# A change to a kernel

A Trainium2 kernel in raw Bass. Each change is traced through the code before it is run; then its result is given, and at the end why.

## The inputs

From the reference program:

~~~python
D_MODEL = 1024
BATCH = 1
SEQ = 256
DEPTH = 2
HEAD_DIM = 64
Q_BLOCK = 128
ROPE_THETA = 10000.0
NORM_EPS = 1e-6
A_HEADS = 8
A_KV_HEADS = 2
IDX_HEADS = 4
IDX_DIM = 64
DSA_TOPK = 256
B_HEADS = 8
B_KV_HEADS = 2
SWA_WINDOW = 128
C_HEADS = 8
C_KV_HEADS = 2
CMP_STRIDE = 16
CMP_LEN = 2 * CMP_STRIDE
CMP_HIDDEN = 128
SLC_BLOCK = 64
SLC_TOPN = 16
NSA_WINDOW = 512
D_HEADS = 8
Q_LORA = 256
KV_LORA = 128
NOPE_DIM = 64
ROPE_DIM = 32
V_DIM = 64
N_EVEN = (DEPTH + 1) // 2
N_ODD = DEPTH // 2
AB_SPLITS = (A_HEADS * HEAD_DIM, A_KV_HEADS * HEAD_DIM, A_KV_HEADS * HEAD_DIM, IDX_HEADS * IDX_DIM, IDX_DIM, IDX_HEADS, A_HEADS * HEAD_DIM, B_HEADS * HEAD_DIM, B_KV_HEADS * HEAD_DIM, B_KV_HEADS * HEAD_DIM, B_HEADS * HEAD_DIM)
AB_COLS = sum(AB_SPLITS)
AB_WIDTH = (A_HEADS + B_HEADS) * HEAD_DIM
CD_SPLITS = (C_HEADS * HEAD_DIM,) + (C_KV_HEADS * HEAD_DIM,) * 6 + (C_HEADS * 3, C_HEADS * HEAD_DIM, Q_LORA, KV_LORA, ROPE_DIM, D_HEADS * V_DIM)
DEPTH_2 = 1
N_MOD = 6
def setup_inputs(seed=0):
    out = dict(first_inputs(seed))
    for name, value in second_inputs(seed + 1).items():
        if name != "x":
            out[name + "_2"] = value
    return out
def setup_inputs(seed=0):
    import zlib
    import numpy as np
    out = dict(_drawn_inputs(seed))
    spreads = {}
    factors = {'a_qk_norm': 8.0,
     'a_kidx_norm': 3.982,
     'b_qk_norm': 8.0,
     'b_sinks': 64.0,
     'cd_norm': 4.69,
     'c_q_norm': 8.0,
     'c_k_norm': 8.0,
     'c_cmp_pe': 4.367,
     'd_q_lat_norm': 8.0,
     'd_kv_lat_norm': 7.853,
     'd_nope_norm': 8.0,
     'd_rope_norm': 8.0,
     'norm1_g_2': 40.739,
     'lambda_q1_2': 8.0,
     'lambda_k1_2': 8.0,
     'lambda_q2_2': 3.318,
     'lambda_k2_2': 8.0,
     'subln_g_2': 200.0,
     'pool_scale_2': 4.389,
     'norm2_g_2': 24.718,
     'b_router_group_2': 44.443,
     'b_router_expert_2': 48.363,
     'final_g_2': 25.505}
    for name, (base, spread) in spreads.items():
        noise = np.random.default_rng([zlib.crc32(name.encode()), seed]).standard_normal(out[name].shape)
        drawn = base * np.exp(spread * noise) if base else spread * noise
        out[name] = jnp.asarray(drawn.astype(out[name].dtype))
    for name, factor in factors.items():
        out[name] = (out[name] * factor).astype(out[name].dtype)
    return out
~~~

## The kernel

This version passes the check below. Parts that the changes do not touch are left out, as marked.

~~~python
import math
from contextlib import ExitStack
import numpy as np
import concourse.bass as bass
from concourse import mybir
P = 128
D = 1024
SEQ = 256
NT = SEQ // P
KD = D // P
HD = 64
NEG = -1.0e30
REMOVED = -3.0e38
EPS = 1e-6
TOPK_ROUNDS = min(256, SEQ // 4) // 8
N_CMP = SEQ // 16 - 1
NE = 32
FC = 4
CAP = 64
SLOTS = 6
SLOT = 4096
LAMBDA_INIT = 0.8 - 0.6 * math.exp(-0.3 * 0)
PAIRS = [4 * g + j for j in range(4) for g in range(2)]
AB_ORDER = [*((f"qa{h}", 64 * h, 64) for h in PAIRS), *((f"qb{h}", 1604 + 64 * h, 64) for h in PAIRS),
# ... lines 25 to 27 left out
CD_ORDER = [*((f"qc{h}", 64 * h, 64) for h in PAIRS), ("ks", 768, 128), ("kw", 1024, 128), ("kr", 2200, 32),
# ... lines 29 to 31 left out
def columns(order):
    at, out = 0, {}
    for name, _, n in order:
        out[name] = at
        at += n
    return out, at
AB, AB_N = columns(AB_ORDER)
CD, CD_N = columns(CD_ORDER)
CONST_SIZES = [("ident", P), ("cos64", NT * 64), ("sin64", NT * 64), ("cos32", NT * 32), ("sin32", NT * 32),
               ("ccos", 64), ("csin", 64), ("cosE", NT * 16), ("sinE", NT * 16), ("causal", P), ("band", P),
               ("cmpmask", NT * 16), ("rank", 8), ("before", P), ("iota", CAP)]
SMALL_SIZES = [("ab_col", KD), ("cd_col", KD), ("qlat_col", 2), ("kvlat_col", 1), ("gain_ab", 5 * 64),
               ("gain_cd", 3 * 64), ("gain_kc", 64), ("gain_kr", 32), ("gain_dq", 96), ("gain_dk", 64),
               ("sinks", 8), ("pe", 32), ("subln", 128), ("pool_scale", 512), ("b_router", 36), ("lambdas", 256),
               ("c_col", KD)]
def offsets(sizes):
    at, out = 0, {}
    for name, n in sizes:
        out[name] = (at, n)
        at += n
    return out, at
CO, CO_N = offsets(CONST_SIZES)
SM, SM_N = offsets(SMALL_SIZES)
UNITS = ([("A", g, t) for t in range(NT) for g in range(2)] + [("B", g, t) for t in range(NT) for g in range(2)],
# ... lines 56 to 58 left out
ALL_UNITS = [u for part in UNITS for u in part]
U0 = [0, 8, 16, 20, 24]
def build(nc, x, ab_w, ab_out_w, cd_w, cmp_w1, cmp_w2, uq_w, ukv_w, cd_out_w, ada_w, ada_b, in_w, pool_mt, pool_w,
          router_w, out_w, norm_rows, gate_w, up_w, down_w, consts, smalls, out):
    F32, BF16, U8 = mybir.dt.float32, mybir.dt.bfloat16, mybir.dt.uint8
    ALU, ACT, AX = mybir.AluOpType, mybir.ActivationFunctionType, mybir.AxisListType
    ctx = ExitStack()
    with ctx:
        def sb(name, shape, dt=F32):
            return ctx.enter_context(nc.sbuf_tensor(name, shape, dt))
        made = {}
        stage_of, before_stage = {}, {}
        def stages(suffix, adds):
            at = 0
            for tag, n in adds:
                stage_of[tag + suffix], before_stage[tag + suffix] = "all" + suffix, at
                at += n
# ... lines 76 to 83 left out
        def upto(name, n):
            return sem(name), before_stage.get(name, 0) + n
        def sem(name):
            name = stage_of.get(name, name)
            if name not in made:
                made[name] = ctx.enter_context(nc.semaphore("s_" + name))
            return made[name]
        ring = [sb(f"ring{i}", [P, SLOT]) for i in range(SLOTS)]
        X = sb("X", [P, NT, D])
        hT = sb("hT", [P, KD, SEQ])
        Y = sb("Y", [P, NT, AB_N])
        MOD = sb("MOD", [P, 6, D])
        QT = sb("QT", [P, 16, SEQ])
        PB = sb("PB", [P, 2, 1024])
        PTB = sb("PTB", [P, 2, 2, 512])
        C = sb("C", [P, CO_N])
        SMB = sb("SMB", [P, SM_N])
# ... lines 101 to 123 left out
        WT = sb("WT", [P, NT, NE])
        bank = [ctx.enter_context(nc.psum_tensor(f"bank{i}", [P, 512], F32)) for i in range(8)]
        MK = sb("MK", [P, NT, NE])
        PM = sb("PM", [P, NT, NE])
        crowd = sb("crowd", [P, 1], mybir.dt.int32)
        zerob = sb("zerob", [P, 512], BF16)
        def const(name, rows=P):
            a, n = CO[name]
            return C[0:rows, a:a + n]
        def small(name, rows=P):
            a, n = SM[name]
            return SMB[0:rows, a:a + n]
# ... lines 136 to 142 left out
        yacc = [Y[:, t, D:2 * D] for t in range(NT)]
        hid = PTB[:, :, :, :].rearrange("p a b n -> p (a b n)")[:, 0:FC * SEQ].rearrange("p (c n) -> p c n", c=FC)
        sig = PB[:, :, :].rearrange("p a n -> p (a n)")[:, 0:FC * SEQ].rearrange("p (c n) -> p c n", c=FC)
        qt_flat = QT[:, :, :].rearrange("p a n -> p (a n)")
        def part(a, n, k=1):
            return qt_flat[:, a:a + n].rearrange("p (k n) -> p k n", k=k)
        XG = [part(512 * i, 512, KD) for i in range(2)]
        SIG = part(1024, FC * CAP, FC)
        HG = [part(1280 + 256 * i, FC * CAP, FC) for i in range(2)]
        SEL = [part(1792 + 128 * i, 128, NT) for i in range(2)]
        SW = part(2048, 256, NT)
        SWT = part(2304, 256, NT)
        YE = qt_flat[:, 2560:3584]
        ones = qt_flat[:, 3584:3712]
        chunks = []
        def rows(w, k):
            return w.rearrange("(p k) n -> p k n", k=k)
        def add_cols(tag, w, total, k=KD):
            for c in range(-(-total // 512)):
                n = min(512, total - 512 * c)
                chunks.append((f"{tag}{c}", [(0, k * n, k, rows(w, k)[:, :, 512 * c:512 * c + n])],
                               (f"{tag}_mm", 2 * c + 2)))
        def add_ada(lo, hi):
            for c in range(lo, hi):
                chunks.append((f"ada{c}", [(0, SLOT, KD, rows(ada_w, KD)[:, :, 512 * c:512 * c + 512])],
                               ("ada_mm", c + 1)))
# ... lines 169 to 183 left out
        NFRONT = len(chunks)
# ... lines 185 to 190 left out
        def weights(name):
            return ring[index[name] % SLOTS]
        def arrived(eng, name):
            i = index[name]
            eng.wait_ge(*upto(f"slot{i % SLOTS}", level[i]))
        def eslot(j):
            return (E0 + j) % SLOTS
        block = ctx.enter_context(nc.Block())
        def score_of(u, h):
            kind, g, t = ALL_UNITS[u]
            K = SEQ if (t or kind == "E") else P
            b = 2 * (u % 2)
            if K == P:
                return bank[b][:, h * P:(h + 1) * P]
            return bank[b + h // 2][:, (h % 2) * SEQ:(h % 2 + 1) * SEQ]
        @block.sync
        def _(sp):
            sp.dma_start(X[:, :, :], x.rearrange("(t p) n -> p t n", p=P)).then_inc(sem("ld_x"), 16)
            for i, (name, parts, _) in enumerate(chunks):
                if name == "abin1":
                    sp.dma_start(C[:, :], consts).then_inc(sem("ld_c"), 16)
                    sp.dma_start(SMB[:, :], smalls).then_inc(sem("ld_s"), 16)
                if i >= SLOTS:
                    s, n = chunks[i - SLOTS][2]
                    sp.wait_ge(*upto(s, n))
                for off, n, k, src in parts:
                    dst = ring[i % SLOTS][:, off:off + n].rearrange("p (k n) -> p k n", k=k)
                    sp.dma_start(dst, src).then_inc(sem(f"slot{i % SLOTS}"), 16)
                if name == "abin5":
                    sp.dma_start(mod_flat[:, 0:3072], ada_b[:, 0:3072]).then_inc(sem("ld_b"), 16)
                if name == "ada9":
                    sp.wait_ge(*upto("pv", U0[3]))
                    sp.dma_start(mod_flat[:, 3072:6144], ada_b[:, 3072:6144]).then_inc(sem("ld_b"), 16)
            srcs = [lambda e: gate_w[bass.ds(e, 1), :, :].rearrange("e (p k) f -> p (e k) f", k=KD),
                    lambda e: up_w[bass.ds(e, 1), :, :].rearrange("e (p k) f -> p (e k) f", k=KD),
                    lambda e: down_w[bass.ds(e, 1), :, :].rearrange("e (p c) n -> p (e c) n", c=FC)]
            def load_expert(j, e):
                k = KD if j % 3 < 2 else FC
                sp.dma_start(ring[eslot(j)][:, :].rearrange("p (k n) -> p k n", k=k), srcs[j % 3](e))\
                  .then_inc(sem(f"slot{eslot(j)}"), 16)
            for j in range(6):
                s, n = chunks[NFRONT - SLOTS + j][2]
                sp.wait_ge(*upto(s, n))
                load_expert(j, j // 3)
            sp.wait_ge(*upto("flag", 1))
            crowded = sp.value_load(crowd[0:1, 0:1], min_val=0, max_val=1)
            with sp.If(crowded == 0):
                with sp.Fori(1, NE // 2) as i:
                    for j in range(6):
                        sp.wait_ge(*upto("g_gu" if j % 3 < 2 else "g_down", i * 2 - 1 + j // 3))
                        load_expert(j, i * 2 + j // 3)
            with sp.Else():
                with sp.Fori(1, NE // 2) as i:
                    for j in range(6):
                        if j % 3 < 2:
                            sp.wait_ge(*upto("gu_mm", i * 8 - 4 + 4 * (j // 3)))
                        else:
                            sp.wait_ge(*upto("down_mm", i * 2 - 1 + (j // 3)))
                        load_expert(j, i * 2 + j // 3)
            sp.wait_ge(*upto("out", NT))
            sp.dma_start(out.rearrange("(t p) n -> p t n", p=P), X[:, :, :]).then_inc(sem("st"), 16)
            sp.wait_ge(*upto("st", 16))
        ROOTS = [("ab", 0, NT), ("abh0", 0, 21), ("abh1", 0, 21), ("cd", 0, NT), ("cdh0", 0, 15), ("cdh1", 0, 15),
                 ("kc", 0, 2), ("dh0", 0, 24), ("dh1", 0, 24), ("e1", 0, NT), ("esub", 0, 8), ("moe", 0, NT),
                 ("fin", 0, NT)]
        ROOT = {r[0]: i + 1 for i, r in enumerate(ROOTS)}
        @block.gpsimd
        def _(pool):
            pool.memset(mhalf[:, :], -0.5).then_inc(sem("half"), 1)
            pool.wait_ge(*upto("half", 1))
            for n, (name, a, k) in enumerate(ROOTS):
                r = N_CMP if name == "kc" else P
                pool.wait_ge(*upto("ms", n + 1))
                pool.tensor_tensor(rs[0:r, a:a + k], st2[0:r, a:a + k], mhalf[0:r, a:a + k], ALU.pow)\
                    .then_inc(sem("root"), 1)
        @block.scalar
        def _(act):
            def sumsq(src, dst, name, scratch):
                act.activation(scratch, src, ACT.Square, accum_out=dst).then_inc(sem(name), 1)
            def evac_T(tag, n, dst, cols=SEQ, col=None):
                for j in range(0, n, 2):
                    act.wait_ge(*upto(tag + "_T", j + 1))
                    if col is None:
                        act.activation(dst(j), bank[4 + j % 4][:, 0:cols(j)], ACT.Copy)\
                           .then_inc(sem(tag + "_Ta"), 1)
                    else:
                        act.activation(dst(j), bank[4 + j % 4][:, 0:cols(j)], ACT.Copy, scale=col(j))\
                           .then_inc(sem(tag + "_Ta"), 1)
            def evac_cols(tag, total, t=0):
                for c in range(-(-total // 512)):
                    n = min(512, total - 512 * c)
                    act.wait_ge(*upto(tag + "_mm", 2 * c + 1))
                    act.activation(Y[:, 0, 512 * c:512 * c + n], bank[(2 * c) % 4][:, 0:n], ACT.Copy)\
                       .then_inc(sem(tag + "_Pa"), 1)
            def norm_rows_of_x(name):
                for t in range(NT):
                    sumsq(X[:, t, :], st[:, t:t + 1], name + "_ss", Y[:, t, 0:D])
            exps = [0]
            def exp_unit(u):
                kind, g, t = ALL_UNITS[u]
                K = SEQ if (t or kind == "E") else P
# ... lines 292 to 301 left out
            def evac_PT(u):
                if ALL_UNITS[u][2] == 0 and ALL_UNITS[u][0] != "E":
                    return
                act.wait_ge(*upto("pT", u + 1))
                if u >= 2:
                    act.wait_ge(*upto("pv", u - 1))
                act.activation(PTB[:, u % 2, 1, :], bank[5][:, :], ACT.Copy).then_inc(sem("ptA"), 1)
            def attention(part):
                lo, hi = U0[part], U0[part + 1]
                exp_unit(lo)
                for u in range(lo, hi):
                    if u + 1 < hi:
                        exp_unit(u + 1)
                    evac_PT(u)
# ... lines 316 to 419 left out
            for t in range(NT):
# ... lines 421 to 423 left out
                act.activation(rt[:, 2, 0:8], rt[:, 2, 0:8], ACT.Exp).then_inc(sem("r_ee"), 1)
            def silu_gates(e, first=False):
                for c in range(FC):
                    act.wait_ge(*upto("gu_mm", e * FC + (c + 1)))
                    if c == 0 and not first:
                        act.wait_ge(*upto("hid", e * FC))
                    act.activation(sig[:, c, :], bank[c][:, 0:SEQ], ACT.Silu).then_inc(sem("hid_e"), 1)
            def take_tokens(e, b, first=False):
                act.wait_ge(*upto("g_x", e + 1))
                if not first:
                    act.wait_ge(*upto("g_gu", e - 1))
                act.activation(XG[b], bank[0][:, :].rearrange("p (k n) -> p k n", k=KD), ACT.Copy)\
                   .then_inc(sem("g_xc"), 1)
            def gathered_silu(e, first=False):
                act.wait_ge(*upto("g_gu", e + 1))
                if not first:
                    act.wait_ge(*upto("g_hid", e))
                act.activation(SIG, bank[1][:, 0:FC * CAP].rearrange("p (k n) -> p k n", k=FC), ACT.Silu)\
                   .then_inc(sem("g_sig"), 1)
            act.wait_ge(*upto("flag", 1))
# ... lines 444 to 465 left out
        def _(v):
            count = {}
            def go(ins, name):
                ins.then_inc(sem(name), 1)
                count[name] = count.get(name, 0) + 1
            def link(ins, name="dve"):
                go(ins, name)
                v.wait_ge(*upto(name, count[name]))
            roots = [0]
            def root(k, scale, rws=P):
                go(v.tensor_scalar(st2[0:rws, 0:k], st[0:rws, 0:k], scale, EPS, ALU.mult, ALU.add), "ms")
                roots[0] += 1
                v.wait_ge(*upto("root", roots[0]))
            def evac_T(tag, n, dst, cols, col=None):
                for j in range(1, n, 2):
                    v.wait_ge(*upto(tag + "_T", j + 1))
                    if col is None:
                        go(v.tensor_copy(dst(j), bank[4 + j % 4][:, 0:cols(j)]), tag + "_Tv")
                    else:
                        go(v.tensor_scalar(dst(j), bank[4 + j % 4][:, 0:cols(j)], col(j), None, ALU.mult), tag + "_Tv")
            def evac_cols(tag, total):
                for c in range(-(-total // 512)):
                    n = min(512, total - 512 * c)
                    v.wait_ge(*upto(tag + "_mm", 2 * c + 2))
                    go(v.tensor_copy(Y[:, 1, 512 * c:512 * c + n], bank[(2 * c + 1) % 4][:, 0:n]), tag + "_Pv")
            def scale_x(name, rows_=None):
                v.wait_ge(*upto(name + "_ss", NT))
                root(NT, 1.0 / D)
                for t in range(NT):
                    if rows_ is None:
                        go(v.tensor_scalar(Y[:, t, 0:D], X[:, t, :], rs[:, t:t + 1], None, ALU.mult), name + "_xn")
                    else:
                        link(v.scalar_tensor_tensor(out=Y[:, t, 0:D], in0=X[:, t, :], scalar=rs[:, t:t + 1],
                                                    in1=MOD[:, rows_[0], :], op0=ALU.mult, op1=ALU.mult))
                        go(v.tensor_tensor(Y[:, t, 0:D], Y[:, t, 0:D], MOD[:, rows_[1], :], ALU.add), name + "_xn")
            def add_x(tag, gate=None):
                for j in range(4):
                    c, t = j // 2, j % 2
                    cols = slice(512 * c, 512 * c + 512)
                    v.wait_ge(*upto(tag + "_mm", j + 1))
                    src = bank[j % 4][:, :]
                    if gate is not None:
                        link(v.tensor_tensor(tmp[:, :], src, MOD[:, gate, cols], ALU.mult))
                        src = tmp[:, :]
                    link(v.tensor_tensor(X[:, t, cols], X[:, t, cols], src, ALU.add), tag + "_x")
            def heads(ap, n, d=HD):
                return ap.rearrange("p (h d) -> p h d", h=n)
            def bc_heads(ap, n, d=HD, rws=P):
                return ap.unsqueeze(1).to_broadcast([rws, n, d])
            def bc_dim(ap, n, d=HD, rws=P):
                return ap.unsqueeze(2).to_broadcast([rws, n, d])
            def rope(z, n, cos, sin, dim, a, b, last, rws=P):
                hf = dim // 2
                go(v.tensor_tensor(a, z, bc_heads(cos, n, dim, rws), ALU.mult), "dve")
                go(v.tensor_tensor(b[:, :, 0:hf], z[:, :, hf:dim], bc_heads(sin[:, 0:hf], n, hf, rws), ALU.mult), "dve")
                link(v.tensor_tensor(b[:, :, hf:dim], z[:, :, 0:hf], bc_heads(sin[:, hf:dim], n, hf, rws), ALU.mult))
                if last:
                    go(v.tensor_tensor(z, a, b, ALU.add), last)
                else:
                    link(v.tensor_tensor(z, a, b, ALU.add))
            def tab(name, t, n):
                a, _ = CO[name]
                return C[:, a + t * n:a + t * n + n]
            def gain_heads(z, name, runs):
                at = 0
                for i, n in enumerate(runs):
                    part, g = heads(z[:, 64 * at:64 * (at + n)], n), small(name)[:, 64 * i:64 * i + 64]
                    go(v.tensor_tensor(part, part, bc_heads(g, n), ALU.mult), "dve")
                    at += n
                v.wait_ge(*upto("dve", count["dve"]))
            def max_unit(u):
                kind, g, t = ALL_UNITS[u]
                K = SEQ if (t or kind == "E") else P
# ... lines 539 to 556 left out
            def evac_PT(u):
                v.wait_ge(*upto("pT", u + 1))
                if u >= 2:
                    v.wait_ge(*upto("pv", u - 1))
                go(v.tensor_copy(PTB[:, u % 2, 0, :], bank[4][:, :]), "ptV")
# ... lines 562 to 595 left out
            def attention(part, between=None):
                lo, hi = U0[part], U0[part + 1]
                max_unit(lo)
                for u in range(lo, hi):
                    if u + 1 < hi:
                        max_unit(u + 1)
                    evac_PT(u)
                    if between is not None:
                        between(u)
                    post(u)
            def ada(c):
                v.wait_ge(*upto("ada_mm", c + 1))
                v.wait_ge(*upto("ld_b", 16 if c < 6 else 32))
                cols = mod_flat[:, 512 * c:512 * c + 512]
                link(v.tensor_tensor(cols, cols, bank[7][:, :], ALU.add), "ada_v")
# ... lines 611 to 638 left out
            for t in range(NT):
                K = P * (t + 1)
# ... lines 641 to 831 left out
            def first_best(vals, n, hot, sc):
                link(v.tensor_reduce(st[:, 0:1], vals, AX.X, ALU.max))
                link(v.tensor_scalar(sc, vals, st[:, 0:1], None, ALU.is_equal))
                link(v.tensor_tensor(sc, sc, rank[:, 0:n], ALU.mult))
                link(v.tensor_reduce(st[:, 1:2], sc, AX.X, ALU.max))
                link(v.tensor_scalar(hot, sc, st[:, 1:2], None, ALU.is_equal))
# ... lines 838 to 871 left out
            link(v.tensor_reduce(st[:, 0:1], bank[2][:, 2 * NE:3 * NE], AX.X, ALU.max))
            go(v.tensor_scalar(crowd[:, :], st[:, 0:1], CAP + 0.5, None, ALU.is_gt), "flag")
            iota = const("iota")
            def dense_experts():
# ... lines 876 to 878 left out
                with v.Fori(0, NE) as e:
                    for c in range(FC):
                        v.wait_ge(*upto("hid_e", e * FC + (c + 1)))
                        v.tensor_tensor(hid[:, c, :], sig[:, c, :], bank[c][:, SEQ:2 * SEQ], ALU.mult).then_inc(sem("hid"), 1)
                    v.wait_ge(*upto("down_mm", e + 1))
# ... lines 884 to 889 left out
            def at(a, t, e):
                return a[:, t, bass.ds(e, 1)] if not isinstance(e, int) else a[:, t, e:e + 1]
            def select(e, b, first=False):
                if not first:
                    v.wait_ge(*upto("g_x", e - 1))
                for t in range(NT):
                    ins = v.tensor_scalar(SEL[b][:, t, :], iota, at(PM, t, e), None, ALU.is_equal)
                ins.then_inc(sem("g_sel"), 1)
            def spread(i, first=False):
                if not first:
                    v.wait_ge(*upto("g_swt", i))
                for s in range(2):
                    for t in range(NT):
                        ins = v.tensor_scalar(SW[:, t, CAP * s:CAP * s + CAP], iota, at(PM, t, i * 2 + s),
                                              at(WT, t, i * 2 + s), ALU.is_equal, ALU.mult)
                ins.then_inc(sem("g_sw"), 1)
            def hidden(e, b, first=False):
                v.wait_ge(*upto("g_sig", e + 1))
                if not first:
                    v.wait_ge(*upto("g_down", e - 1))
                v.tensor_tensor(HG[b], SIG, bank[1][:, FC * CAP:2 * FC * CAP].rearrange("p (k n) -> p k n", k=FC),
                                ALU.mult).then_inc(sem("g_hid"), 1)
            def outputs(e, s, i, first=False):
                v.wait_ge(*upto("g_down", e + 1))
                if not first and s == 0:
                    v.wait_ge(*upto("g_add", i))
                r = slice(CAP * s, CAP * s + CAP)
                for c in range(2):
                    ins = v.tensor_copy(YE[r, 512 * c:512 * c + 512], bank[2 + c][r, :])
                ins.then_inc(sem("g_ye"), 1)
            def turned(i, first=False):
                v.wait_ge(*upto("g_swt", i + 1))
                if not first:
                    v.wait_ge(*upto("g_add", i))
                v.tensor_copy(SWT, bank[0][:, 0:SEQ].rearrange("p (t n) -> p t n", t=NT)).then_inc(sem("g_swc"), 1)
            v.wait_ge(*upto("flag", 1))
            crowded = v.value_load(crowd[0:1, 0:1], min_val=0, max_val=1)
            with v.If(crowded == 0):
                select(0, 0, True)
                select(1, 1, True)
                spread(0, True)
                hidden(0, 0, True)
                outputs(0, 0, 0, True)
                turned(0, True)
                select(2, 0)
                hidden(1, 1, True)
                outputs(1, 1, 0, True)
                with v.Fori(1, NE // 2 - 1) as i:
                    select(i * 2 + 1, 1)
                    spread(i)
                    hidden(i * 2, 0)
                    outputs(i * 2, 0, i)
                    turned(i)
                    select(i * 2 + 2, 0)
                    hidden(i * 2 + 1, 1)
                    outputs(i * 2 + 1, 1, i)
                i = NE // 2 - 1
                select(NE - 1, 1)
                spread(i)
                hidden(NE - 2, 0)
                outputs(NE - 2, 0, i)
                turned(i)
                hidden(NE - 1, 1)
                outputs(NE - 1, 1, i)
                v.wait_ge(*upto("g_add", NE // 2))
                for t in range(NT):
                    for c in range(2):
                        cols = slice(512 * c, 512 * c + 512)
                        ins = v.tensor_tensor(yacc[t][:, cols], bank[4 + 2 * t + c][:, :], MOD[:, 5, cols], ALU.mult)
                        ins.then_inc(sem("gated"), 1)
            with v.Else():
                dense_experts()
# ... lines 962 to 975 left out
        def _(pe):
            def transposes(tag, srcs):
                for j, pieces in enumerate(srcs):
                    if j >= 4:
                        pe.wait_ge(*upto(tag + ("_Tv" if j % 2 else "_Ta"), (j - 4) // 2 + 1))
                    at = 0
                    for src in pieces:
                        n = 1
                        for s in src.shape[1:]:
                            n *= s
                        ins = pe.transpose(bank[4 + j % 4][0:n, at:at + P], src, ident)
                        at += P
                    ins.then_inc(sem(tag + "_T"), 1)
            def transpose_rows(tag, base):
                transposes(tag, [[Y[:, t, base + k:base + D:KD] for t in range(NT)] for k in range(KD)])
                pe.wait_ge(*upto(tag + "_Ta", KD // 2))
                pe.wait_ge(*upto(tag + "_Tv", KD // 2))
# ... lines 993 to 1005 left out
            def score_unit(u):
                kind, g, t = ALL_UNITS[u]
                K = SEQ if (t or kind == "E") else P
# ... lines 1009 to 1011 left out
                for h in range(4):
                    dst = score_of(u, h)
                    if kind in "AB":
                        q, k = (0, 8) if kind == "A" else (4, 9)
                        lhs, rhs = QT[rows_, q + h, t * P:(t + 1) * P], QT[rows_, k, 0:K]
                    elif kind in "SW":
                        lhs, rhs = QT[rows_, h, t * P:(t + 1) * P], QT[rows_, 4 if kind == "S" else 5, 0:K]
                    elif kind == "D":
                        lhs, rhs = QT[0:96, 4 * g + h, t * P:(t + 1) * P], QT[0:96, 8 + 4 * g + h, 0:K]
                    else:
# ... lines 1022 to 1024 left out
                    if kind == "A":
                        ins = pe.matmul(dst, identb[:, :], dmask[:, t, 0:K], start=False, stop=True)
                    elif kind != "E":
                        if kind == "B" and t == 1:
                            pe.matmul(dst[:, 0:P], identb[:, :], bandb[:, :], start=False, stop=False)
                        ins = pe.matmul(dst[:, K - P:K], identb[:, :], causb[:, :], start=False, stop=True)
                ins.then_inc(sem("score"), 1)
            pt_a = [0]
            def value(kind, g, h, kb):
                if kind in "AB":
                    a = AB["va" if kind == "A" else "vb"] + 64 * g
                    return Y[:, kb, a:a + 64]
                if kind in "SW":
                    a = CD["vs" if kind == "S" else "vw"] + 64 * g
                    return Y[:, kb, a:a + 64]
                if kind == "D":
                    a = 64 * (4 * g + h)
                    return Dv[:, kb, a:a + 64]
                a = 1024 + 128 * (2 * g + h % 2)
                return Y[:, kb, a:a + 128]
            def finish_unit(u, between=None):
                kind, g, t = ALL_UNITS[u]
                nb = 2 if (t or kind == "E") else 1
                K = nb * P
# ... lines 1049 to 1056 left out
                ins.then_inc(sem("pT"), 1)
                if between is not None:
                    between(u)
                pe.wait_ge(*upto("ptV", u + 1))
# ... lines 1061 to 1071 left out
            def attention(part, between=None):
                lo, hi = U0[part], U0[part + 1]
                score_unit(lo)
                for u in range(lo, hi):
                    if u + 1 < hi:
                        score_unit(u + 1)
                    finish_unit(u, between)
            def ada(c):
                arrived(pe, f"ada{c}")
                if c > 0:
                    pe.wait_ge(*upto("ada_v", c))
                w = weights(f"ada{c}")[:, :].rearrange("p (k n) -> p k n", k=KD)
                for k in range(KD):
                    ins = pe.matmul(bank[7][:, :], silu_c[:, k, :], w[:, k, :], start=(k == 0), stop=(k == KD - 1))
                ins.then_inc(sem("ada_mm"), 1)
# ... lines 1087 to 1091 left out
            def tr(y0, n=128):
                return [Y[:, t, y0:y0 + n] for t in range(NT)]
            def pair(y0, j):
                return tr(y0 + P * j)
# ... lines 1096 to 1104 left out
            for t in range(NT):
                K = P * (t + 1)
# ... lines 1107 to 1122 left out
            cq = CD["cq"]
            kinds = [pair(CD["qc0"], j) for j in range(4)] + [tr(CD["ks"]), tr(CD["kw"]), tr(CD["kc0"]), tr(CD["kc1"])]
            transposes("cdq", [sum(kinds[2 * i:2 * i + 2], []) for i in range(4)] + [tr(CD["ckv"])] +
                       [[Y[:, t, cq + k:cq + 256:2] for k in range(2) for t in range(NT)]])
# ... lines 1127 to 1155 left out
            def latent_queries(t):
                for b, cols in ((2 * t, slice(0, 512)), (2 * t + 1, slice(512, 768))):
                    for k in range(2):
                        ins = pe.matmul(bank[b][:, 0:cols.stop - cols.start], QT[:, 10 + k, t * P:(t + 1) * P],
                                        uq[:, k, cols], start=(k == 0), stop=(k == 1))
                    ins.then_inc(sem("uq_mm"), 1)
# ... lines 1162 to 1241 left out
            pe.wait_ge(*upto("r_e", 2))
            def expert(e, s, i, first):
                def landed(j):
                    pe.wait_ge(*upto(f"slot{eslot(j)}", i * 16 + (loads_of[eslot(j)] + 16)))
                wg, wu, wd = [ring[eslot(3 * s + j)][:, :].rearrange("p (k n) -> p k n", k=KD if j < 2 else FC)
                              for j in range(3)]
                landed(3 * s)
                landed(3 * s + 1)
                for c in range(FC):
                    if not first:
                        pe.wait_ge(*upto("hid", e * FC + (c - 3)))
                    for w, a in ((wg, 0), (wu, SEQ)):
                        for k in range(KD):
                            ins = pe.matmul(bank[c][:, a:a + SEQ], w[:, k, c:512:FC], hT[:, k, :],
                                            start=(k == 0), stop=(k == KD - 1))
                    ins.then_inc(sem("gu_mm"), 1)
                landed(3 * s + 2)
                if not first:
                    pe.wait_ge(*upto("acc", e * 4))
                for c in range(FC):
                    pe.wait_ge(*upto("hid", e * FC + (c + 1)))
                    for j in range(4):
                        ins = pe.matmul(bank[4 + j][:, :], hid[:, c, (j // 2) * P:(j // 2 + 1) * P],
                                        wd[:, c, 512 * (j % 2):512 * (j % 2) + 512],
                                        start=(c == 0), stop=(c == FC - 1))
                ins.then_inc(sem("down_mm"), 1)
            pe.wait_ge(*upto("mk", 8))
            pe.wait_ge(*upto("ones", 2))
            before = const("before")
            pe.matmul(bank[2][:, 0:NE], before, MK[:, 0, :], start=True, stop=True).then_inc(sem("place"), 1)
            pe.matmul(bank[2][:, NE:2 * NE], before, MK[:, 1, :], start=True, stop=False)
            pe.matmul(bank[2][:, NE:2 * NE], ones, MK[:, 0, :], start=False, stop=True).then_inc(sem("place"), 1)
            pe.matmul(bank[2][:, 2 * NE:3 * NE], ones, MK[:, 0, :], start=True, stop=False)
            pe.matmul(bank[2][:, 2 * NE:3 * NE], ones, MK[:, 1, :], start=False, stop=True).then_inc(sem("place"), 1)
            def gather(e, b):
                pe.wait_ge(*upto("g_sel", e + 1))
                for k in range(KD):
                    for t in range(NT):
                        ins = pe.matmul(bank[0][:, CAP * k:CAP * k + CAP], Y[:, t, k:D:KD], SEL[b][:, t, :],
                                        start=(t == 0), stop=(t == NT - 1))
                ins.then_inc(sem("g_x"), 1)
            def slot_views(s):
                return [ring[eslot(3 * s + j)][:, :].rearrange("p (k n) -> p k n", k=KD if j < 2 else FC)
                        for j in range(3)]
            def slot_landed(j, i):
                pe.wait_ge(*upto(f"slot{eslot(j)}", i * 16 + (loads_of[eslot(j)] + 16)))
            def gate_up(e, s, i, first=False):
                wg, wu, _ = slot_views(s)
                slot_landed(3 * s, i)
                slot_landed(3 * s + 1, i)
                pe.wait_ge(*upto("g_xc", e + 1))
                if not first:
                    pe.wait_ge(*upto("g_hid", e))
                for c in range(FC):
                    for w, a in ((wg, 0), (wu, FC * CAP)):
                        for k in range(KD):
                            ins = pe.matmul(bank[1][:, a + CAP * c:a + CAP * c + CAP], w[:, k, c:512:FC], XG[s][:, k, :],
                                            start=(k == 0), stop=(k == KD - 1))
                ins.then_inc(sem("g_gu"), 1)
            def down(e, s, i, first=False):
                wd = slot_views(s)[2]
                slot_landed(3 * s + 2, i)
                pe.wait_ge(*upto("g_hid", e + 1))
                if not first:
                    pe.wait_ge(*upto("g_ye", e))
                for h in range(2):
                    for c in range(FC):
                        ins = pe.matmul(bank[2 + h][CAP * s:CAP * s + CAP, :], HG[s][:, c, :],
                                        wd[:, c, 512 * h:512 * h + 512], start=(c == 0), stop=(c == FC - 1))
                ins.then_inc(sem("g_down"), 1)
            def turn_spread(i):
                pe.wait_ge(*upto("g_sw", i + 1))
                for t in range(NT):
                    ins = pe.transpose(bank[0][:, P * t:P * t + P], SW[:, t, :], ident)
                ins.then_inc(sem("g_swt"), 1)
            def add_outputs(i, last=False):
                pe.wait_ge(*upto("g_swc", i + 1))
                pe.wait_ge(*upto("g_ye", i * 2 + 2))
                for t in range(NT):
                    for c in range(2):
                        ins = pe.matmul(bank[4 + 2 * t + c][:, :], SWT[:, t, :], YE[:, 512 * c:512 * c + 512],
                                        start=False, stop=last)
                ins.then_inc(sem("g_add"), 1)
            def pair_of_experts(i, first=False, last=False):
                gate_up(i * 2, 0, i, first)
                if not first:
                    add_outputs(i - 1)
                gather(i * 2 + 1, 1)
                down(i * 2, 0, i, first)
                pe.wait_ge(*upto("g_xc", i * 2 + 2))
                turn_spread(i)
                gate_up(i * 2 + 1, 1, i)
                if not last:
                    pe.wait_ge(*upto("g_swc", i + 1))
                    gather(i * 2 + 2, 0)
                down(i * 2 + 1, 1, i)
            pe.wait_ge(*upto("flag", 1))
            crowded = pe.value_load(crowd[0:1, 0:1], min_val=0, max_val=1)
            with pe.If(crowded == 0):
                for b in range(4, 8):
                    pe.matmul(bank[b][:, :], identb[:, :], zerob[:, :], start=True, stop=False)
                gather(0, 0)
                pair_of_experts(0, first=True)
                with pe.Fori(1, NE // 2 - 1) as i:
                    pair_of_experts(i)
                pair_of_experts(NE // 2 - 1, last=True)
                add_outputs(NE // 2 - 1, last=True)
            with pe.Else():
                expert(0, 0, 0, True)
                expert(1, 1, 0, False)
                with pe.Fori(1, NE // 2) as i:
                    for s in range(2):
                        expert(i * 2 + s, s, i, False)
def shape_constants():
    f = np.float32
    def tables(pos, dim, theta):
        inv = np.power(f(theta), -np.arange(0, dim, 2, dtype=f) / f(dim)).astype(f)
        ang = pos.astype(f)[:, None] * inv[None, :]
        c, s = np.cos(ang), np.sin(ang)
        return np.concatenate([c, c], 1).astype(f), np.concatenate([-s, s], 1).astype(f)
    def tiles(a):
        return a.reshape(NT, P, -1).transpose(1, 0, 2).reshape(P, -1)
# ... lines 1364 to 1374 left out
    c["before"] = np.where(q < k, 1.0, 0.0)
    c["iota"] = np.broadcast_to(np.arange(CAP), (P, CAP))
    c["causal"] = np.where(k > q, NEG, 0.0)
    c["band"] = np.where(k <= q, NEG, 0.0)
# ... lines 1379 to 1393 left out
def kernel(**inputs):
# ... lines 1395 to 1397 left out
    def permuted(w, order):
        return np.ascontiguousarray(np.concatenate([w[:, o:o + n] for _, o, n in order], axis=1))
    def row(v):
        return np.broadcast_to(np.asarray(v).reshape(1, -1), (P, np.asarray(v).size))
# ... lines 1402 to 1416 left out
    arrays = {
# ... lines 1418 to 1426 left out
        "smalls": np.concatenate([s[name] for name, _ in SMALL_SIZES], axis=1)}
    nc = bacc.Bacc("TRN2", target_bir_lowering=False, num_devices=1, dynamic_dma_scratch_size=1024)
    feed, args = {}, {}
    for name, v in arrays.items():
        v = np.ascontiguousarray(v)
        feed[f"in_{name}"] = v
        args[name] = nc.dram_tensor(f"in_{name}", v.shape, mybir.dt.from_np(v.dtype), kind="ExternalInput").ap()
    args["out"] = nc.dram_tensor("out_0", (SEQ, D), mybir.dt.float32, kind="ExternalOutput").ap()
# ... lines 1435 to 1438 left out
~~~

## The check

Each version is built for the chip and then run in the instruction-level simulator with its race detector on. The run must end, and the outputs must be finite and agree with the reference within bounds. A version can fail by a data race, a semaphore race, a deadlock, NaN or inf, wrong values, a read of memory that it has not written, or a refusal by the build. The simulator fills memory that was never written with NaN and refuses most reads of bytes that still belong to an earlier tile.

## Change 1, to the kernel above

~~~diff
--- before.py
+++ after.py
@@ -237,7 +237,10 @@
             with sp.If(crowded == 0):
                 with sp.Fori(1, NE // 2) as i:
                     for j in range(6):
-                        sp.wait_ge(*upto("g_gu" if j % 3 < 2 else "g_down", i * 2 - 1 + j // 3))
+                        if j % 3 < 2:
+                            sp.wait_ge(*upto("g_gu", i * 2 - 1 + j // 3))
+                        else:
+                            sp.wait_ge(*upto("g_down", i * 4 - 2 + 2 * (j // 3)))
                         load_expert(j, i * 2 + j // 3)
             with sp.Else():
                 with sp.Fori(1, NE // 2) as i:
@@ -906,50 +909,47 @@
             def hidden(e, b, first=False):
                 v.wait_ge(*upto("g_sig", e + 1))
                 if not first:
-                    v.wait_ge(*upto("g_down", e - 1))
+                    v.wait_ge(*upto("g_down", e * 2 - 2))
                 v.tensor_tensor(HG[b], SIG, bank[1][:, FC * CAP:2 * FC * CAP].rearrange("p (k n) -> p k n", k=FC),
                                 ALU.mult).then_inc(sem("g_hid"), 1)
             def outputs(e, s, i, first=False):
-                v.wait_ge(*upto("g_down", e + 1))
                 if not first and s == 0:
                     v.wait_ge(*upto("g_add", i))
                 r = slice(CAP * s, CAP * s + CAP)
                 for c in range(2):
-                    ins = v.tensor_copy(YE[r, 512 * c:512 * c + 512], bank[2 + c][r, :])
-                ins.then_inc(sem("g_ye"), 1)
-            def turned(i, first=False):
+                    v.wait_ge(*upto("g_down", e * 2 + (c + 1)))
+                    v.tensor_copy(YE[r, 512 * c:512 * c + 512], bank[2 + c][r, :]).then_inc(sem("g_ye"), 1)
+            def turned(i):
                 v.wait_ge(*upto("g_swt", i + 1))
-                if not first:
-                    v.wait_ge(*upto("g_add", i))
                 v.tensor_copy(SWT, bank[0][:, 0:SEQ].rearrange("p (t n) -> p t n", t=NT)).then_inc(sem("g_swc"), 1)
             v.wait_ge(*upto("flag", 1))
             crowded = v.value_load(crowd[0:1, 0:1], min_val=0, max_val=1)
             with v.If(crowded == 0):
                 select(0, 0, True)
                 select(1, 1, True)
+                select(2, 0)
+                hidden(0, 0, True)
+                select(3, 1)
                 spread(0, True)
-                hidden(0, 0, True)
+                hidden(1, 1, True)
                 outputs(0, 0, 0, True)
-                turned(0, True)
-                select(2, 0)
-                hidden(1, 1, True)
-                outputs(1, 1, 0, True)
                 with v.Fori(1, NE // 2 - 1) as i:
-                    select(i * 2 + 1, 1)
+                    turned(i - 1)
+                    select(i * 2 + 2, 0)
+                    hidden(i * 2, 0)
+                    outputs(i * 2 - 1, 1, i - 1)
+                    select(i * 2 + 3, 1)
                     spread(i)
-                    hidden(i * 2, 0)
+                    hidden(i * 2 + 1, 1)
                     outputs(i * 2, 0, i)
-                    turned(i)
-                    select(i * 2 + 2, 0)
-                    hidden(i * 2 + 1, 1)
-                    outputs(i * 2 + 1, 1, i)
                 i = NE // 2 - 1
-                select(NE - 1, 1)
+                turned(i - 1)
+                hidden(NE - 2, 0)
+                outputs(NE - 3, 1, i - 1)
                 spread(i)
-                hidden(NE - 2, 0)
+                hidden(NE - 1, 1)
                 outputs(NE - 2, 0, i)
                 turned(i)
-                hidden(NE - 1, 1)
                 outputs(NE - 1, 1, i)
                 v.wait_ge(*upto("g_add", NE // 2))
                 for t in range(NT):
@@ -1273,79 +1273,94 @@
             pe.matmul(bank[2][:, NE:2 * NE], ones, MK[:, 0, :], start=False, stop=True).then_inc(sem("place"), 1)
             pe.matmul(bank[2][:, 2 * NE:3 * NE], ones, MK[:, 0, :], start=True, stop=False)
             pe.matmul(bank[2][:, 2 * NE:3 * NE], ones, MK[:, 1, :], start=False, stop=True).then_inc(sem("place"), 1)
-            def gather(e, b):
-                pe.wait_ge(*upto("g_sel", e + 1))
-                for k in range(KD):
+            def gather(e, b, ks=range(KD)):
+                if ks[0] == 0:
+                    pe.wait_ge(*upto("g_sel", e + 1))
+                for k in ks:
                     for t in range(NT):
                         ins = pe.matmul(bank[0][:, CAP * k:CAP * k + CAP], Y[:, t, k:D:KD], SEL[b][:, t, :],
                                         start=(t == 0), stop=(t == NT - 1))
-                ins.then_inc(sem("g_x"), 1)
+                if ks[-1] == KD - 1:
+                    ins.then_inc(sem("g_x"), 1)
             def slot_views(s):
                 return [ring[eslot(3 * s + j)][:, :].rearrange("p (k n) -> p k n", k=KD if j < 2 else FC)
                         for j in range(3)]
             def slot_landed(j, i):
                 pe.wait_ge(*upto(f"slot{eslot(j)}", i * 16 + (loads_of[eslot(j)] + 16)))
-            def gate_up(e, s, i, first=False):
+            def gate_up(e, s, c):
                 wg, wu, _ = slot_views(s)
-                slot_landed(3 * s, i)
-                slot_landed(3 * s + 1, i)
-                pe.wait_ge(*upto("g_xc", e + 1))
-                if not first:
-                    pe.wait_ge(*upto("g_hid", e))
-                for c in range(FC):
-                    for w, a in ((wg, 0), (wu, FC * CAP)):
-                        for k in range(KD):
-                            ins = pe.matmul(bank[1][:, a + CAP * c:a + CAP * c + CAP], w[:, k, c:512:FC], XG[s][:, k, :],
-                                            start=(k == 0), stop=(k == KD - 1))
-                ins.then_inc(sem("g_gu"), 1)
-            def down(e, s, i, first=False):
+                for w, a in ((wg, 0), (wu, FC * CAP)):
+                    for k in range(KD):
+                        ins = pe.matmul(bank[1][:, a + CAP * c:a + CAP * c + CAP], w[:, k, c:512:FC], XG[s][:, k, :],
+                                        start=(k == 0), stop=(k == KD - 1))
+                if c == FC - 1:
+                    ins.then_inc(sem("g_gu"), 1)
+            def down(e, s, i, q, first=False):
                 wd = slot_views(s)[2]
-                slot_landed(3 * s + 2, i)
-                pe.wait_ge(*upto("g_hid", e + 1))
-                if not first:
-                    pe.wait_ge(*upto("g_ye", e))
-                for h in range(2):
-                    for c in range(FC):
-                        ins = pe.matmul(bank[2 + h][CAP * s:CAP * s + CAP, :], HG[s][:, c, :],
-                                        wd[:, c, 512 * h:512 * h + 512], start=(c == 0), stop=(c == FC - 1))
-                ins.then_inc(sem("g_down"), 1)
+                h = q // 2
+                if q == 0:
+                    slot_landed(3 * s + 2, i)
+                    pe.wait_ge(*upto("g_hid", e + 1))
+                if q % 2 == 0 and not first:
+                    pe.wait_ge(*upto("g_ye", e * 2 + (h - 1)))
+                for c in range(2 * (q % 2), 2 * (q % 2) + 2):
+                    ins = pe.matmul(bank[2 + h][CAP * s:CAP * s + CAP, :], HG[s][:, c, :],
+                                    wd[:, c, 512 * h:512 * h + 512], start=(c == 0), stop=(c == FC - 1))
+                if q % 2 == 1:
+                    ins.then_inc(sem("g_down"), 1)
             def turn_spread(i):
                 pe.wait_ge(*upto("g_sw", i + 1))
                 for t in range(NT):
                     ins = pe.transpose(bank[0][:, P * t:P * t + P], SW[:, t, :], ident)
                 ins.then_inc(sem("g_swt"), 1)
-            def add_outputs(i, last=False):
-                pe.wait_ge(*upto("g_swc", i + 1))
-                pe.wait_ge(*upto("g_ye", i * 2 + 2))
-                for t in range(NT):
-                    for c in range(2):
-                        ins = pe.matmul(bank[4 + 2 * t + c][:, :], SWT[:, t, :], YE[:, 512 * c:512 * c + 512],
-                                        start=False, stop=last)
-                ins.then_inc(sem("g_add"), 1)
-            def pair_of_experts(i, first=False, last=False):
-                gate_up(i * 2, 0, i, first)
-                if not first:
-                    add_outputs(i - 1)
-                gather(i * 2 + 1, 1)
-                down(i * 2, 0, i, first)
-                pe.wait_ge(*upto("g_xc", i * 2 + 2))
-                turn_spread(i)
-                gate_up(i * 2 + 1, 1, i)
-                if not last:
+            def add_outputs(i, q, last=False):
+                if q == 0:
                     pe.wait_ge(*upto("g_swc", i + 1))
-                    gather(i * 2 + 2, 0)
-                down(i * 2 + 1, 1, i)
+                    pe.wait_ge(*upto("g_ye", i * 4 + 4))
+                ins = pe.matmul(bank[4 + q][:, :], SWT[:, q // 2, :], YE[:, 512 * (q % 2):512 * (q % 2) + 512],
+                                start=False, stop=last)
+                if q == 3:
+                    ins.then_inc(sem("g_add"), 1)
+            def stage(e, s, i, first=False, last=False):
+                pe.wait_ge(*upto("g_xc", e + 1))
+                if s == 0 and not first:
+                    turn_spread(i - 1)
+                slot_landed(3 * s, i)
+                slot_landed(3 * s + 1, i)
+                if not (first and s == 0):
+                    pe.wait_ge(*upto("g_hid", e))
+                for q in range(FC):
+                    gate_up(e, s, q)
+                    if not (last and s == 1):
+                        if q == 0 and s == 0 and not first:
+                            pe.wait_ge(*upto("g_swc", i))
+                        gather(e + 1, 1 - s, range(2 * q, 2 * q + 2))
+                    if s == 1:
+                        down(e - 1, 0, i, q, first)
+                        if not first:
+                            add_outputs(i - 1, q)
+                    elif not first:
+                        down(e - 1, 1, i - 1, q)
             pe.wait_ge(*upto("flag", 1))
             crowded = pe.value_load(crowd[0:1, 0:1], min_val=0, max_val=1)
             with pe.If(crowded == 0):
                 for b in range(4, 8):
                     pe.matmul(bank[b][:, :], identb[:, :], zerob[:, :], start=True, stop=False)
                 gather(0, 0)
-                pair_of_experts(0, first=True)
+                pe.wait_ge(*upto("g_xc", 1))
+                stage(0, 0, 0, first=True)
+                stage(1, 1, 0, first=True)
                 with pe.Fori(1, NE // 2 - 1) as i:
-                    pair_of_experts(i)
-                pair_of_experts(NE // 2 - 1, last=True)
-                add_outputs(NE // 2 - 1, last=True)
+                    stage(i * 2, 0, i)
+                    stage(i * 2 + 1, 1, i)
+                i = NE // 2 - 1
+                stage(NE - 2, 0, i)
+                stage(NE - 1, 1, i, last=True)
+                turn_spread(i)
+                for q in range(4):
+                    down(NE - 1, 1, i, q)
+                for q in range(4):
+                    add_outputs(i, q, last=True)
             with pe.Else():
                 expert(0, 0, 0, True)
                 expert(1, 1, 0, False)
~~~

### Trace

1. Hunks in order.
   - `sp` loop: the `g_down` target goes from `i * 2 - 1 + j // 3` to `i * 4 - 2 + 2 * (j // 3)`; ring slots j=2 and j=5.
   - `hidden`: `g_down` target becomes `e * 2 - 2`; guards HG.
   - `outputs`: one `g_down` wait and one `g_ye` increment per half c; banks 2 and 3, YE.
   - `turned`: the `g_add` wait is removed; SWT, bank 0.
   - DVE schedule: selects move earlier and spreads later, behind the even `hidden`, `turned` and odd outputs move a trip later; SEL, SW, SWT, YE, HG.
   - PE: `gather`, `gate_up`, `down` and `add_outputs` are cut into quarters, and `stage` interleaves them; banks 0 to 7, slots, all g_ semaphores but `g_sig`.

2. Units of `g_down`. `down` increments at `if q % 2 == 1`, so twice per expert: expert e brings it to 2e+1 (bank 2) and 2e+2 (bank 3). `sp` at trip i, j=2, replaces the `wd` of expert 2i-2, complete at 4i-2, which matches. For j=5 expert 2i-1 completes at 4i, which matches. At i=1 the targets are 2 and 4; at i=15, 58 and 60. `hidden(e)` rewrites HG[e%2], last read by `down(e-2)`, complete at 2e-2. All three agree.

3. Units of `g_ye`. DVE increments once per copy: 2e+1 for bank 2, 2e+2 for bank 3. `down(e)` waits `e * 2 + (h - 1)`: 2e-1 before bank 2 and 2e before bank 3, which are the copies of expert e-1 from those banks. Could DVE read a half of bank 2 while PE writes its other half? The wait closes that, and the halves are different quadrants anyway. Reading bank 2 while PE writes bank 3 is the new overlap; the Trainium skill's PSUM page names a collision by bank and quadrant, and these are different banks. `add_outputs(i)` waits `i * 4 + 4`, both halves of experts 2i and 2i+1.

4. First trips on PE. `gather(0)` gives g_x=1, then `g_xc` 1. `stage(0)`: gate_up(0) and gather(1) need g_sel 2, leaving g_gu=1, g_x=2. `stage(1)`: g_xc 2, g_hid 1, gather(2) needs g_sel 3, down(0) has `first=True`; ends with g_gu=2, g_x=3, g_down=2.
   DVE beside it: select 0 and 1, select(2) waits g_x 1, hidden(0) waits g_sig 1, select(3) waits g_x 2, spread(0), hidden(1) waits g_sig 2, outputs(0) waits g_down 1 and 2. Each target is produced without needing a later DVE instruction: g_sel 3 comes before hidden(0), and gather(2) needs only that. No cycle.

5. Trip i=1. `stage(2)`: g_xc 3, turn_spread(0) needs g_sw 1, g_hid 2; gate_up quarter 0; wait g_swc 1, given by `turned(0)`, the first instruction of the DVE trip after g_swt 1. gather(3) needs g_sel 4, given in the prologue. down(1) needs g_ye 1, then 2, given by outputs(0). Ends with g_down=4, g_x=4, g_gu=3.
   DVE: select(4) waits g_x 3, hidden(2) waits g_sig 3 and g_down 2, outputs(1) waits g_down 3 and 4, select(5) waits g_x 4, spread(1) waits g_swt 1.
   `stage(3)`: g_hid 3, gather(4) needs g_sel 5, down(2) needs g_ye 3 and 4, add_outputs(0) needs g_swc 1 and g_ye 4. hidden(3) waits g_sig 4 and g_down 4; outputs(2) waits g_add 1 and g_down 5, 6. All are supplied by `stage(3)`, which does not wait on either. No cycle.

6. Slots against PE. Stage 2i needs slots 0 and 1, loaded after g_gu 2i-1 (stage 2i-2). Before that, `sp` passes the previous trip's j=5 at g_down 4i-4, from down(2i-3) in stage 2i-2. Slots 3 and 4 sit behind g_down 4i-2, from down(2i-2) in stage 2i-1, and g_gu 2i, also that stage. The j=5 wait of 4i is met in stage 2i. `down(e - 1, 1, i - 1, q)` waits for slot 5 with index i-1, the load of expert 2i-1. Consistent.

7. ACT order, partly unseen (the calls after its `flag` wait are left out). The helpers require silu(e) after g_gu e+1 and take_tokens(e+1) after g_x e+2 and g_gu e. Stage e produces both g_gu e+1 and g_x e+2, and none of its inner waits needs either: its down uses expert e-1. So silu(e) first or take(e+1) first both run. Running take(e+2) before silu(e) was impossible before as well: for even e the old gather(e+2) followed gate_up(e+1), which waits g_hid e+1; for odd e it likewise followed gate_up(e+1).

8. Bank 0. Does the transpose overwrite gathered tokens? `stage` first waits g_xc e+1, so take_tokens(e) has read them. Does gather(e+1) overwrite the transpose before DVE copies it? `pe.wait_ge(*upto("g_swc", i))` stands before its first quarter, and trip i's turned(i-1) brings exactly i. The `g_x` increment rides on k=7 only. Bank 1 is rewritten after g_hid e, which follows both silu(e-1) and hidden(e-1).

9. Split accumulation. In `down`, start is at c=0 and stop at c=3, with q=0/1 filling bank 2 and q=2/3 bank 3. Between c=1 and c=2 PE issues gate_up (bank 1), gather (bank 0) and possibly add_outputs (banks 4 to 7). The skill's PSUM page says a first matmul clears bits only in its own bank and quadrants, so the partial sum in bank 2 keeps its bits. Banks 4 to 7 see only `start=False` after the zero matmuls. Gate and up groups each finish before the next starts in bank 1.

10. The removed `g_add` wait in `turned`. turned(i-1) overwrites SWT, last read by add_outputs(i-2), which brings g_add to i-1. The preceding DVE call `outputs(i * 2, 0, i)` of trip i-1 waited g_add ≥ i-1. At i=1 nothing has read SWT. At i=15, turned(14) follows outputs(28,0,14), which waited 14; the final turned(15) follows outputs(30,0,15), which waited 15. Covered.
   YE: outputs(2i-1,1,i-1) has no g_add wait, but outputs(2i-2,0,i-1) came earlier on the same engine with the wait for i-1. Rows 64 to 127 are therefore free.
   SW: spread(i) waits g_swt i, the end of turn_spread(i-1). SEL: select(e) waits g_x e-1, the end of gather(e-2).

11. Last trip. Trip 14 selects 30 and 31, so g_sel reaches 32 and `PM` stays in range. `stage(30)`: turn_spread(14), g_swc 15 from turned(14), gather(31), down(29) with g_ye 57 and 58 from outputs(28). hidden(30), outputs(29) at g_down 59 and 60, spread(15) at g_swt 15. `stage(31)`: no gather, down(30), add_outputs(14), g_add=15. outputs(30) waits 15, 61 and 62. turn_spread(15) writes bank 0 after g_xc 32; turned(15) waits g_swt 16; down(31) needs g_hid 32 and g_ye 61, 62; outputs(31) waits 63 and 64; add_outputs(15) needs g_swc 16 and g_ye 64, and g_add becomes 16 as DVE awaits. All 32 experts are handled once.

12. Operands: every matmul and copy keeps its old views, dtypes and bank spans; no new buffer exists. Loop expressions such as `(i*2-1)*2+1` are affine, as `e * FC + (c - 3)` with `e = i * 2 + s` is.

13. Weighing: no fault is found. The riskiest new access is the SWT overwrite in `turned` without its own wait, closed by `v.wait_ge(*upto("g_add", i))` in the preceding `outputs`. The remaining risk is the unseen ACT sequence. The forecast is that the check passes.

Verdict before the run: it passes the check (chance of passing: 90 in 100).

### Result

The version passed the check.

## Why change 1 passed

A near version failed with a data race:

~~~text
PsumBankConflict: PSUM bank conflict (core 0): Activation READ(bank0) and the earlier PE WRITE(bank0) both use PSUM bank 0, partitions 0-31, and nothing orders them: the earlier instruction is PE instruction #1508 and engine Activation is only synchronized with PE instructions through #1504.
Prior Instruction I-4192 :  PE Matmult out=[dt.float32@bank0_set+128:[[512, 128], [1, 128]]] in=[dt.float32@C_set:[[1192, 128], [1, 128]], dt.float32@QT_set+2176:[[4096, 128], [1, 128]]] start_tensor_calc=True stop_tensor_calc=True is_transpose=True tile_size=(128, 128) tile_position=(0, 0)  update:S[s_g_swt]++1
[cut]
~~~

From that version to this one:

~~~diff
--- before.py
+++ after.py
@@ -1323,9 +1323,9 @@
                     ins.then_inc(sem("g_add"), 1)
             def stage(e, s, i, first=False, last=False):
+                pe.wait_ge(*upto("g_xc", e + 1))
                 if s == 0 and not first:
                     turn_spread(i - 1)
                 slot_landed(3 * s, i)
                 slot_landed(3 * s + 1, i)
-                pe.wait_ge(*upto("g_xc", e + 1))
                 if not (first and s == 0):
                     pe.wait_ge(*upto("g_hid", e))
~~~

Bank 0 takes three uses in turn: the tokens of `gather`, the transposed spread of `turn_spread`, then the next `gather`. An even `stage` opens with `pe.wait_ge(*upto("g_xc", e + 1))`, so `take_tokens(e)` has read the tokens before `turn_spread(i - 1)` writes. `pe.wait_ge(*upto("g_swc", i))` then holds the next gather until `turned(i - 1)` has copied the spread.

In the near version the `g_xc` wait stood after the transposes. Their only explicit wait, `g_sw`, comes from DVE and orders nothing against that Activation read. The message shows it: Activation READ of bank 0 against the PE write that updates `s_g_swt` (#1508), with Activation synchronized only through PE #1504. The read is likely the copy in `take_tokens`. Its `g_x` wait orders it after the gather, not against the following transposes.

The kernel before the change kept `pe.wait_ge(*upto("g_xc", i * 2 + 2))` just before `turn_spread(i)`. The rule is in the Trainium skill's PSUM page: two engines on one bank and quadrant must be ordered. The near version was not run on a chip.

The trace in hindsight. The forecast was right. Step 8 decided it: it named the `g_xc` wait ahead of the transpose and the `g_swc` wait after it.

Step 5 is false where it says "All are supplied by `stage(3)`": the g_down 4 that hidden(3) needs comes from down(1) in `stage(2)`, as that step's own count says. No cycle follows from the correction. Step 4 says too little with "gather(2) needs only that": `stage(1)` also waits g_xc 2 and g_hid 1 ahead of that gather, as the same step lists. Both follow from what `stage(0)` produces, so the step's conclusion stands. The remaining counts hold on recount, 58 and 60 for `sp` at i=15 and g_add 16 at the end among them.

Step 7 rests on Activation calls that are left out; the pass settles that doubt for the simulator.

To carry over. When a software pipeline moves a PE write into a shared PSUM bank earlier, check that the wait for the other engine's last read of that bank stands before the write, not merely before the next matmul group.
